# Explicit engine-queue ordering for the opening weight and activation stream, with finer first cuts, later LoRA weight loads and merge-bias loads on the sync queue

A Trainium2 kernel in Tile, reviewed for correctness before it was run.

## The reference

~~~python
import jax, jax.numpy as jnp
from jax import lax
import numpy as np
D_MODEL = 2048
BATCH = 1
SEQ = 256
DEPTH = 1
CHUNK = 64
D_BRANCH = D_MODEL // 2
HEAD_DIM = 64
RWKV_HEADS = D_BRANCH // HEAD_DIM
ATTN_HEADS = D_BRANCH // HEAD_DIM
LORA_DECAY = 64
LORA_ICLR = 64
DECAY_SCALE = 0.606531
PAST_CHUNKS = 8
PAST = PAST_CHUNKS * CHUNK
BAND = (PAST_CHUNKS + 1) * CHUNK
REL_CLIP = 256
N_BRANCH = 2
NORM_EPS = 1e-6
GN_EPS = 64e-5
IN_SIZES = (D_BRANCH,) * 8 + (D_MODEL,) * 2
D_IN = sum(IN_SIZES)
kernel_name = "hybrid_rwkv7_chunkattn_gated_block"
def _rms_norm(x, g):
    xf = x.astype(jnp.float32)
    y = xf * lax.rsqrt(jnp.mean(xf * xf, axis=-1, keepdims=True) + NORM_EPS)
    return (y * g.astype(jnp.float32)).astype(x.dtype)
def _shift(x):
    return jnp.pad(x, ((0, 0), (1, 0), (0, 0)))[:, :-1]
def _rwkv7_mixer(h, p_r, p_k, p_v, mu_rkv, mu_wa, w0, w1, w2, a0, a1, a2,
                 k_k, k_a, r_k, ln_x_g, ln_x_b):
    B, S, _ = h.shape
    H, N = RWKV_HEADS, HEAD_DIM
    f32 = jnp.float32
    r = p_r + (_shift(p_r) - p_r) * mu_rkv[0]
    k = p_k + (_shift(p_k) - p_k) * mu_rkv[1]
    v = p_v + (_shift(p_v) - p_v) * mu_rkv[2]
    dh = _shift(h) - h
    xw = h + dh * mu_wa[0]
    xa = h + dh * mu_wa[1]
    w = jnp.exp(-DECAY_SCALE * jax.nn.sigmoid((w0 + jnp.tanh(xw @ w1) @ w2).astype(f32)))
    a = jax.nn.sigmoid((a0 + (xa @ a1) @ a2).astype(f32))
    r = r.astype(f32)
    k = k.astype(f32)
    v = v.astype(f32)
    kk = (k * k_k.astype(f32)).reshape(B, S, H, N)
    kk = kk / jnp.maximum(jnp.sqrt(jnp.sum(kk * kk, axis=-1, keepdims=True)), 1e-12)
    k = k * (1.0 + (a - 1.0) * k_a.astype(f32))
    r4, k4, v4 = (t.reshape(B, S, H, N) for t in (r, k, v))
    w4, a4 = w.reshape(B, S, H, N), a.reshape(B, S, H, N)
    def step(state, inp):
        rt, wt, kt, vt, kkt, at = inp
        sa = jnp.einsum('bhvk,bhk->bhv', state, -kkt)
        state = (state * wt[:, :, None, :] + sa[..., None] * (kkt * at)[:, :, None, :]
                 + vt[..., :, None] * kt[..., None, :])
        yt = jnp.einsum('bhvk,bhk->bhv', state, rt)
        return state, yt
    seq_major = tuple(jnp.swapaxes(t, 0, 1) for t in (r4, w4, k4, v4, kk, a4))
    state0 = jnp.zeros((B, H, N, N), f32)
    _, y = lax.scan(step, state0, seq_major)
    y = jnp.swapaxes(y, 0, 1)
    mean = jnp.mean(y, axis=-1, keepdims=True)
    var = jnp.mean(jnp.square(y - mean), axis=-1, keepdims=True)
    y = ((y - mean) * lax.rsqrt(var + GN_EPS)).reshape(B, S, D_BRANCH)
    y = y * ln_x_g.astype(f32) + ln_x_b.astype(f32)
    bonus = jnp.sum(r4 * k4 * r_k.astype(f32), axis=-1, keepdims=True) * v4
    y = y + bonus.reshape(B, S, D_BRANCH)
    return y.astype(h.dtype)
def _chunk_band_attention(q, k, v, rel_bias):
    B, S, _ = q.shape
    H, Dh = ATTN_HEADS, HEAD_DIM
    n_chunks = S // CHUNK
    q = q.reshape(B, S, H, Dh) * (Dh ** -0.5)
    kp = jnp.pad(k.reshape(B, S, H, Dh), ((0, 0), (PAST, 0), (0, 0), (0, 0)))
    vp = jnp.pad(v.reshape(B, S, H, Dh), ((0, 0), (PAST, 0), (0, 0), (0, 0)))
    qi = jnp.arange(CHUNK)[:, None]
    kj = jnp.arange(BAND)[None, :]
    rel_idx = jnp.clip(qi - kj + PAST, -REL_CLIP, REL_CLIP) + REL_CLIP
    bias = rel_bias[:, rel_idx].astype(jnp.float32)
    key_offsets = jnp.arange(BAND) - PAST
    def one_chunk(c):
        start = c * CHUNK
        qc = lax.dynamic_slice_in_dim(q, start, CHUNK, axis=1)
        kc = lax.dynamic_slice_in_dim(kp, start, BAND, axis=1)
        vc = lax.dynamic_slice_in_dim(vp, start, BAND, axis=1)
        s = jnp.einsum('bqhd,bkhd->bhqk', qc, kc).astype(jnp.float32) + bias
        valid = (start + key_offsets) >= 0
        s = jnp.where(valid[None, None, None, :], s, jnp.float32(-1e30))
        p = jax.nn.softmax(s, axis=-1).astype(vc.dtype)
        return jnp.einsum('bhqk,bkhd->bqhd', p, vc)
    o = lax.map(one_chunk, jnp.arange(n_chunks))
    return jnp.moveaxis(o, 0, 1).reshape(B, S, H * Dh)
def setup_inputs(seed: int = 0) -> dict:
    key = jax.random.key(seed)
    ks = jax.random.split(key, 24)
    L, D, DB, H, N = DEPTH, D_MODEL, D_BRANCH, RWKV_HEADS, HEAD_DIM
    nrm = lambda k, shape, s: jax.random.normal(k, shape, jnp.float32) * s
    return {
        "x": nrm(ks[0], (BATCH, SEQ, D), 1.0),
        "pre_norm_g": 1.0 + nrm(ks[1], (L, D), 0.02),
        "post_norm_g": 1.0 + nrm(ks[2], (L, D), 0.02),
        "w_in": nrm(ks[3], (L, D, D_IN), D ** -0.5),
        "mu_rkv": jax.random.uniform(ks[4], (L, 3, DB), jnp.float32),
        "mu_wa": jax.random.uniform(ks[5], (L, 2, D), jnp.float32),
        "w0": -1.5 + nrm(ks[6], (L, DB), 1.0),
        "w1": nrm(ks[7], (L, D, LORA_DECAY), D ** -0.5),
        "w2": nrm(ks[8], (L, LORA_DECAY, DB), 0.5 * LORA_DECAY ** -0.5),
        "a0": nrm(ks[9], (L, DB), 0.3),
        "a1": nrm(ks[10], (L, D, LORA_ICLR), D ** -0.5),
        "a2": nrm(ks[11], (L, LORA_ICLR, DB), 0.5 * LORA_ICLR ** -0.5),
        "k_k": 0.85 + nrm(ks[12], (L, DB), 0.02),
        "k_a": 1.0 + nrm(ks[13], (L, DB), 0.02),
        "r_k": nrm(ks[14], (L, H, N), 0.1),
        "ln_x_g": 1.0 + nrm(ks[15], (L, DB), 0.02),
        "ln_x_b": nrm(ks[16], (L, DB), 0.02),
        "rel_bias": nrm(ks[17], (L, ATTN_HEADS, 2 * REL_CLIP + 1), 0.1),
        "w_branch_rwkv": nrm(ks[18], (L, DB, D), DB ** -0.5),
        "w_branch_attn": nrm(ks[19], (L, DB, D), DB ** -0.5),
        "b_merge": nrm(ks[20], (L, N_BRANCH, D), 0.1),
        "w_out": nrm(ks[21], (L, D, D), D ** -0.5),
    }
def reference(x, pre_norm_g, post_norm_g, w_in, mu_rkv, mu_wa, w0, w1, w2, a0, a1, a2,
              k_k, k_a, r_k, ln_x_g, ln_x_b, rel_bias, w_branch_rwkv, w_branch_attn,
              b_merge, w_out):
    split_points = np.cumsum(IN_SIZES)[:-1].tolist()
    for l in range(DEPTH):
        h = _rms_norm(x, pre_norm_g[l])
        proj = h @ w_in[l]
        p_r, p_k, p_v, z_r, q_a, k_a_att, v_a, z_a, m_r, m_a = jnp.split(
            proj, split_points, axis=-1)
        y_r = _rwkv7_mixer(h, p_r, p_k, p_v, mu_rkv[l], mu_wa[l], w0[l], w1[l], w2[l],
                           a0[l], a1[l], a2[l], k_k[l], k_a[l], r_k[l],
                           ln_x_g[l], ln_x_b[l]) * jax.nn.silu(z_r)
        y_a = _chunk_band_attention(q_a, k_a_att, v_a, rel_bias[l]) * jax.nn.silu(z_a)
        u_r = y_r @ w_branch_rwkv[l]
        u_a = y_a @ w_branch_attn[l]
        merged = (jax.nn.sigmoid(m_r + b_merge[l, 0]) * u_r
                  + jax.nn.sigmoid(m_a + b_merge[l, 1]) * u_a)
        o = merged @ w_out[l]
        x = x + _rms_norm(o, post_norm_g[l])
    return x
_first_inputs = setup_inputs
def setup_inputs(seed=0):
    import zlib
    import numpy as np
    out = dict(_first_inputs(seed))
    spreads = {}
    factors = {'post_norm_g': 11.184,
     'k_k': 63.073,
     'k_a': 3.233,
     'ln_x_g': 12.905,
     'ln_x_b': 12.687,
     'rel_bias': 17.086}
    for name, (base, spread) in spreads.items():
        noise = np.random.default_rng([zlib.crc32(name.encode()), seed]).standard_normal(out[name].shape)
        drawn = base * np.exp(spread * noise) if base else spread * noise
        out[name] = __import__('jax').numpy.asarray(drawn.astype(out[name].dtype))
    for name, factor in factors.items():
        out[name] = (out[name] * factor).astype(out[name].dtype)
    return out
_narrow_inputs = setup_inputs
def setup_inputs(seed=0):
    out = dict(_narrow_inputs(seed))
    wider = {'post_norm_g': 3.13, 'k_k': 8.6, 'ln_x_g': 3.29, 'ln_x_b': 3.29}
    for name, times in wider.items():
        mean = out[name].mean()
        out[name] = (mean + times * (out[name] - mean)).astype(out[name].dtype)
    return out
_drawn_inputs = setup_inputs
def setup_inputs(seed=0):
    import zlib
    import numpy as np
    out = dict(_drawn_inputs(seed))
    spreads = {}
    factors = {}
    for name, (base, spread) in spreads.items():
        noise = np.random.default_rng([zlib.crc32(name.encode()), seed]).standard_normal(out[name].shape)
        drawn = base * np.exp(spread * noise) if base else spread * noise
        out[name] = __import__('jax').numpy.asarray(drawn.astype(out[name].dtype))
    for name, factor in factors.items():
        out[name] = (out[name] * factor).astype(out[name].dtype)
    return out
~~~

## The kernel before

This version passed the check below.

Parts that the change does not touch are left out, as marked.

~~~python
from collections import deque
from contextlib import ExitStack
import concourse.bass as bass
import concourse.tile as tile
from concourse import mybir
from concourse.masks import make_identity
from concourse._compat import with_exitstack
F32 = mybir.dt.float32
F32R = mybir.dt.float32r
AF = mybir.ActivationFunctionType
ALU = mybir.AluOpType
AX = mybir.AxisListType
PSUM = bass.MemoryType.PSUM
DRAM = bass.MemoryType.DRAM
QF = 2
QB = 2
BQ = 2
BD = 1
NR = 3
NH = 4
NL = 4
ZI = 6
NWARM = 11
FIRST = ((0, 2), (2, 2))
ORDER = "q0 r2 v0 z0 v1 r6 r0 z2 q2 r4 q4 q6 z4 z6"
P = 128
D = 2048
DB = 1024
T = 256
C = 64
KT = D // P
KB = DB // P
DECAY = 0.606531
NORM_EPS = 1e-6
GN_EPS = 64e-5
V_PRE, V_MUW, V_MUA = 0, 16, 32
V_MUR, V_MUK, V_MUV = 48, 56, 64
V_A0, V_KK, V_KA, V_RK, V_LG, V_LB = 72, 80, 88, 96, 104, 112
NV = 120
H_A0, H_KA = 0, 8
O_R, O_K, O_V, O_ZR, O_Q, O_KA, O_VA, O_ZA, O_MR, O_MA = (
    0, 1024, 2048, 3072, 4096, 5120, 6144, 7168, 8192, 10240)
@with_exitstack
def kernel_body(ctx: ExitStack, tc, x, xt, vecs, w_in, wa1, w2, a2, w0, rel, w_br, w_ba, w_out, post_g, bm, out):
    nc = tc.nc
    PE, ACT, DVE, POOL = nc.tensor, nc.scalar, nc.vector, nc.gpsimd
    cp = ctx.enter_context(tc.tile_pool(name="cp", bufs=1))
    st = ctx.enter_context(tc.tile_pool(name="st", bufs=3))
    bg = ctx.enter_context(tc.tile_pool(name="bg", bufs=1))
    tp = ctx.enter_context(tc.tile_pool(name="tp", bufs=2))
    pm = ctx.enter_context(tc.tile_pool(name="pm", bufs=2, space=PSUM))
    ps = ctx.enter_context(tc.tile_pool(name="ps", bufs=4, space=PSUM))
    dr = ctx.enter_context(tc.tile_pool(name="dr", bufs=2, space=DRAM))
    def small(name):
        return ps.tile([P, 512], F32, tag="sm", name=name)
    def col(t, o):
        return t[:, o:o + 1]
    def split(h, l, src):
        ACT.activation(h, src, AF.Copy)
        DVE.tensor_tensor(l, src, h.bitcast(F32), op=ALU.subtract)
    def w_tile(nm):
        return st.tile([P, 4, 256], F32, tag="raw", name=f"raw_{nm}", bufs=NR)
    def w_load(src, k0, c0, nm):
        t = w_tile(nm)
        nc.sync.dma_start(t, src[k0 * P:(k0 + 4) * P, c0:c0 + 256].rearrange("(k p) c -> p k c", p=P))
        return t
    def wide_chunks(src, c0, nm):
        def load(g):
            t = w_tile(f"{nm}{g}")
            nc.sync.dma_start(t.rearrange("p k c -> p (k c)").rearrange("p (k c) -> p k c", k=2),
                              src[g * 256:(g + 1) * 256, c0:c0 + 512].rearrange("(k p) c -> p k c", p=P))
            return t
        return [lambda g=g: load(g) for g in range(src.shape[0] // 256)]
    def chunks(src, ktiles, c0, nm):
        return [lambda g=g: w_load(src, g * 4, c0, f"{nm}{g}") for g in range(ktiles // 4)]
    vt = cp.tile([P, NV], F32, name="vt")
    nc.scalar.dma_start(vt, vecs)
    raw8 = bg.tile([P, 8, 4, 256], F32, tag="hth", name="raw8")
    hn = []
    hr = [bg.tile([P, n, 2, T], F32R, tag=t, name=f"hr_{t}") for t, n in (("A", 8), ("yrl", 4), ("yrh", 4))]
    xT = [bg.tile([P, 8, T], F32, tag=t, name=f"xT_{t}") for t in ("UV", "R")]
    xs2 = bg.tile([P, 4, T], F32, tag="bon", name="xs2")
    warm = cp.tile([P, 2], F32, name="warm")
    DVE.memset(warm, 1.0)
    ACT.activation(warm[:, 0:1], warm[:, 1:2], AF.Sqrt)
    wo = tp.tile([P, P], F32, tag="kk", name="wo")
    DVE.memset(wo, 1.0)
    wp = small("wp")
    for n in range(NWARM):
        PE.matmul(wp[:, 0:P], wo, wo, start=True, stop=True)
    def h_raw(k):
        t = hr[0][:, k] if k < 8 else hr[1 + (k - 8) // 4][:, k % 4]
        return t[:, 0, :], t[:, 1, :]
    def h_norm(k):
        return hn[0][:, k]
    def first_raw(g):
        def f(wh, wl):
            xg = xT[g // 2][:, (g % 2) * 4:(g % 2) * 4 + 4, :]
            raw = raw8[:, 2 * g]
            for k, n in FIRST if g == 0 else ((0, 4),):
                rows = slice((4 * g + k) * P, (4 * g + k + n) * P)
                nc.sync.dma_start(xg[:, k:k + n, :], xt[rows, :].rearrange("(k p) t -> p k t", p=P))
                (nc.sync if g else nc.scalar).dma_start(raw[:, k:k + n, :], w_in[rows, O_K:O_K + 256].rearrange("(k p) c -> p k c", p=P))
            for k, n in FIRST if g == 0 else ((0, 4),):
                for i in range(k, k + n):
                    kk = 4 * g + i
                    hk = h_raw(kk)
                    ACT.activation(hk[0], xg[:, i, :], AF.Copy, scale=col(vt, V_PRE + kk))
                    DVE.scalar_tensor_tensor(hk[1], xg[:, i, :], col(vt, V_PRE + kk), hk[0].bitcast(F32),
                                             op0=ALU.mult, op1=ALU.subtract)
                split(wh[:, k:k + n, :], wl[:, k:k + n, :], raw[:, k:k + n, :])
        f.whole = True
        return f
    def second_raw(g):
        def f(wh, wl):
            raw = raw8[:, 2 * g + 1]
            nc.sync.dma_start(raw, w_in[g * 512:(g + 1) * 512, O_R:O_R + 256].rearrange("(k p) c -> p k c", p=P))
            split(wh, wl, raw)
            xg = xT[g // 2][:, (g % 2) * 4:(g % 2) * 4 + 4, :]
            if g == 0:
                tc.keep_in_program_order(ACT.activation(xs2, xg, AF.Square))
            else:
                sq = bg.tile([P, 4, T], F32, tag=("v", "s", "v")[g - 1], name=f"xsq{g}")
                ACT.activation(sq, xg, AF.Square)
                DVE.tensor_tensor(xs2, xs2, sq, op=ALU.add)
            if g > 1:
                lora_weights(g - 2)
        f.whole = True
        return f
    ident = cp.tile([P, P], F32, name="ident")
    make_identity(nc, ident)
    rones = tp.tile([P, 2, T], F32, tag="zs", name="rones", bufs=1)
    ones = rones[:, 1, 0:P]
    POOL.memset(ones, 1.0)
    onesb = cp.tile([P, P], F32, name="onesb")
    POOL.memset(onesb, 0.0)
    POOL.memset(onesb[0:64, 0:64], 1.0)
    POOL.memset(onesb[64:128, 64:128], 1.0)
    onesr = cp.tile([P, P], F32R, name="onesr")
    DVE.tensor_copy(onesr, onesb)
    cen = cp.tile([P, P], F32, name="cen")
    DVE.scalar_tensor_tensor(cen, onesb, -1.0 / 64.0, ident, op0=ALU.mult, op1=ALU.add)
    eps = cp.tile([P, 3], F32, name="eps")
# ... lines 144 to 146 left out
    cum = cp.tile([P, 2, 65], F32, name="cum")
# ... lines 148 to 154 left out
    msk = cp.tile([P, 2, C], F32, name="msk")
    mtmp = tp.tile([P, 2, C], F32, tag="ta", name="mtmp")
# ... lines 157 to 160 left out
    m16 = cp.tile([P, C], F32, name="m16")
    POOL.memset(m16, 0.0)
    mt2 = tp.tile([P, C], F32, tag="ta", name="mt2")
# ... lines 164 to 171 left out
    om = cp.tile([P, 24], F32, name="om")
    DVE.tensor_scalar(om, vt[:, V_MUR:V_MUR + 24], -1.0, 1.0, op0=ALU.mult, op1=ALU.add)
    hv = cp.tile([P, 16], F32, name="hv")
    for o, v in ((H_A0, V_A0), (H_KA, V_KA)):
        DVE.tensor_scalar_mul(hv[:, o:o + 8], vt[:, v:v + 8], 0.5)
    side, back = deque(), deque()
    def step(d, n):
        while n > 0 and d:
            try:
                next(d[0])
# ... lines 182 to 194 left out
    plan = []
    def product(nm, raws, act, token_major, done=None, quota=1, before=None, wide=False, first=False):
        plan.append(dict(nm=nm, raws=raws, act=act, tm=token_major, done=done, quota=quota, before=before, wide=wide, first=first))
    def project(nm, c0, done, token_major=False, quota=1, **kw):
        product(nm, chunks(w_in, KT, c0, nm), kw.pop("act", h_norm), token_major, done, quota, **kw)
    def matmuls(acc, q, m, kk, k, wh, wl, first, last):
        a = q["act"](kk)
        ms = slice(m * P, (m + 1) * P)
        o = acc[:, m, 0:256]
        pair = not isinstance(a, tuple)
        if q["wide"]:
            wh, wl = (t.rearrange("p k c -> p (k c)").rearrange("p (k c) -> p k c", k=2) for t in (wh, wl))
# ... lines 207 to 216 left out
    def run_plan():
        steps = [(q, g) for g in range(4) for q in plan[:2]] + [(q, g) for q in plan[2:] for g in range(len(q["raws"]))]
        parts = {}
        def prepare(n):
            q, g = steps[n]
            if q is plan[-1] and g == len(q["raws"]) - 1:
                wh = bg.tile([P, 4, 256], F32R, tag="v", name="wh_last")
                wl = bg.tile([P, 4, 256], F32R, tag="bon", name="wl_last")
            else:
                wh, wl = (st.tile([P, 4, 256], F32R, tag=t, name=f"{t}_{q['nm']}{g}", bufs=n) for t, n in (("wh", NH), ("wl", NL)))
# ... lines 227 to 233 left out
        for n, (q, g) in enumerate(steps):
# ... lines 235 to 237 left out
            if g == 0:
# ... lines 239 to 242 left out
                else:
                    q["acc"] = pm.tile([P, 2, 512], F32, tag="mm", name=f"acc_{q['nm']}")
            acc = q["acc"]
            ng = len(q["raws"])
            if q is plan[-1]:
                if g == ng - 1:
                    for m in range(2):
                        o = acc if not m else small("acc_last").unsqueeze(1).to_broadcast([P, 2, 512])
                        for kk in range(4 * ng):
                            matmuls(o, q, m, kk, kk % 4, *parts[n - ng + 1 + kk // 4], kk == 0, kk == 4 * ng - 1)
                        q["done"](o, m)
            elif q["wide"]:
                for m in range(2):
                    for k in range(2):
                        kk = 2 * g + k
                        matmuls(acc, q, m, kk, k, *parts[n], kk == 0, kk == 2 * ng - 1)
            else:
                if isinstance(q["act"](0), tuple) or q["tm"]:
                    cuts = [range(k, k + i) for k, i in FIRST] if n == 0 else (range(4),)
                else:
                    cuts = ()
                    wh, wl = parts[n]
                    for low in range(2):
                        for m in range(2):
                            for k in range(4):
                                a = q["act"](4 * g + k)
                                ms = slice(m * P, (m + 1) * P)
                                if low:
                                    PE.matmul(acc[:, m, 0:256], wl[:, k, ms], a[:, 0, :], start=False, stop=g == ng - 1 and k == 3)
                                else:
                                    PE.matmul(acc[:, m, :], wh[:, k, ms], a.rearrange("p n t -> p (n t)"), start=g == 0 and k == 0, stop=False)
                for ks in cuts:
                    for m in range(2):
                        for k in ks:
                            kk = 4 * g + k
                            one = q["first"]
                            matmuls(acc, q, m, kk, k, *parts[n], kk == 0 and (m == 0 or not one), kk == 4 * ng - 1 and (m == 1 or not one))
            if q is not plan[-1]:
                pump(q["quota"])
                if g == ng - 1 and q["done"]:
                    q["done"](acc)
    rbc = rones[:, 0, :]
    rb2 = rbc.unsqueeze(1).to_broadcast([P, 2, T])
    def norm_factor():
        DVE.tensor_tensor(xs2[:, 0:2, :], xs2[:, 0:2, :], xs2[:, 2:4, :], op=ALU.add)
        DVE.tensor_tensor(xs2[:, 0, :], xs2[:, 0, :], xs2[:, 1, :], op=ALU.add)
        pb = small("rb")
        PE.matmul(pb[:, :T], ones, xs2[:, 0, :], start=True, stop=True)
        ACT.activation(rbc, pb[:, :T], AF.Sqrt, scale=1.0 / D, bias=eps[:, 0:1])
        DVE.reciprocal(rbc, rbc)
    def normalise():
        hn.append(bg.tile([P, KT, 2, T], F32R, tag="hth", name="hn"))
        for g in range(4):
            xg = xT[g // 2][:, (g % 2) * 4:(g % 2) * 4 + 4, :]
            hg = hn[0][:, 4 * g:4 * g + 4]
            for i in range(4):
                DVE.scalar_tensor_tensor(xg[:, i, :], xg[:, i, :], col(vt, V_PRE + 4 * g + i), rbc, op0=ALU.mult, op1=ALU.mult)
            split(hg[:, :, 0, :], hg[:, :, 1, :], xg)
            yield
        RA.append(bg.tile([P, 2 * DB], F32, tag="R", name="RA"))
        nc.sync.dma_start(RA[0][64:128, DB:2 * DB], a2)
        POOL.memset(RA[0][0:64, DB:2 * DB], 0.0)
    def take(out, acc, raw=False):
        if raw:
            DVE.tensor_tensor(out, acc[:, :, 0:256], rb2, op=ALU.mult)
        else:
            ACT.activation(out, acc[:, :, 256:512], AF.Copy)
            DVE.tensor_tensor(out, acc[:, :, 0:256], out, op=ALU.add)
    w2e = bg.tile([65, DB], F32, tag="w2", name="w2e")
    RA = []
    zw = cp.tile([65, T], F32, name="zw")
    za = cp.tile([P, T], F32, name="za")
    POOL.memset(za[0:64, :], 0.0)
    POOL.memset(zw[64:65, :], 1.0)
    lab = []
    def lora_weights(q):
        if not q:
            ab = bg.tile([P, 8, 256], F32, tag="AB1", name="lab0")
            lab.extend((ab[:, 0:4], ab[:, 4:8]))
        else:
            lab.extend(bg.tile([P, 4, 256], F32, tag=t, name=f"lab_{t}") for t in ("Y", "s"))
        for g in (2 * q, 2 * q + 1):
            nc.sync.dma_start(lab[g][:, :, 0:128], wa1[g * 512:(g + 1) * 512, :].rearrange("(k p) c -> p k c", p=P))
    def lora_raw(g):
        def f(wh, wl):
            ab = lab[g]
            for n, o in ((0, V_MUW), (1, V_MUA)):
                mu = vt[:, o + 4 * g:o + 4 * g + 4].unsqueeze(2).to_broadcast([P, 4, 64])
                DVE.tensor_tensor(ab[:, :, 128 + 64 * n:192 + 64 * n], ab[:, :, 64 * n:64 * n + 64], mu, op=ALU.mult)
            split(wh, wl, ab)
        f.whole = True
        return f
    def lora_done(acc):
        sh = tp.tile([P, 2, T + 1], F32, tag="xs", name="lsh", bufs=2)
        POOL.memset(sh[:, :, 0:1], 0.0)
        take(sh[:, :, 1:T + 1], acc, True)
        t = tp.tile([P, T], F32, tag="ta", name="lz")
        DVE.tensor_tensor(t, sh[:, 0, 1:T + 1], sh[:, 1, 1:T + 1], op=ALU.subtract)
        DVE.tensor_tensor(t[0:64], t[0:64], sh[0:64, 1, 0:T], op=ALU.add)
        DVE.tensor_tensor(za[64:128], t[64:128], sh[64:128, 1, 0:T], op=ALU.add)
        ACT.activation(zw[0:64, :], t[0:64], AF.Tanh)
    yrt = []
    def yr(j):
        return yrt[0][:, j] if j < 4 else yrt[j // 2 - 1][:, j % 2]
    G = [None, None]
    HS = (slice(0, 64), slice(64, 128))
    SB = cp.tile([P, 4, 2, C], F32, name="SB")
    POOL.memset(SB, 0.0)
    def group_new(g):
        d = {}
        d["AB"] = [bg.tile([P, 2, 4, 4, C], F32, tag=(("AB0", "AB1"), ("yrl", "yrh"))[g][q], name=f"AB{g}{q}") for q in range(2)]
        d["v"] = bg.tile([P, 4, T], F32, tag="v", name=f"v{g}")
        d["bon"] = bg.tile([P, 4, T], F32, tag="bon", name=f"bon{g}")
        d["f"] = bg.tile([P, 4, 4], F32, tag="f", name=f"f{g}", bufs=2)
        d["s"] = bg.tile([P, 2, 512], F32, tag="s", name=f"s{g}")
        d["k"], d["r"] = {}, {}
        return d
    def group_decay(g):
        d = G[g]
        for i in range(2):
            p = small(f"lw{g}{i}")
            PE.matmul(p, zw[0:65, i * P:(i + 1) * P], w2e[0:65, g * 512:(g + 1) * 512], start=True, stop=True)
            ACT.activation(d["s"][:, i, :], p, AF.Tanh, scale=0.5)
            DVE.tensor_scalar(d["s"][:, i, :], d["s"][:, i, :], 0.5, 0.5, op0=ALU.mult, op1=ALU.add)
            yield
    def head_sums(sq, nm):
        hi, lo = (tp.tile([P, 2, T], F32R, tag="ta", name=f"{nm}{n}") for n in "hl")
        split(hi, lo, sq)
        p = small(nm)
        for n, t in enumerate((hi, lo)):
            PE.matmul(p, onesr, t.rearrange("p m t -> p (m t)"), start=n == 0, stop=n == 1)
        return p
    def duo_front(j0):
        g = j0 // 4
# ... lines 377 to 380 left out
        if "A" not in d:
            d["A"] = bg.tile([P, 2, 4, 4, 2, C], F32, tag="A", name=f"A{g}")
            d["UV"] = bg.tile([P, 2, 4, 4, C], F32, tag="UV", name=f"UV{g}")
# ... lines 384 to 386 left out
        def ab(n, hs=slice(0, P)):
            return AB[hs, :, :, n, :].rearrange("p j c t -> p (j c) t")
        def ch(t, hs=slice(0, P)):
            return t[hs].rearrange("p j (c t) -> p (j c) t", c=4)
        sq = tp.tile([P, 2, T], F32, tag="kk", name=f"sq{j0}")
        for m in range(2):
            ACT.activation(sq[:, m, :], k[:, m, :], AF.Square, scale=col(vt, V_KK + j0 + m))
        pn = head_sums(sq, f"pn{j0}")
        rn = tp.tile([P, 2, T], F32, tag="rn", name=f"rn{j0}", bufs=1)
        ACT.activation(rn.rearrange("p m t -> p (m t)"), pn, AF.Sqrt)
        yield
        pp = tp.tile([P, 8, 65], F32, tag="pp", name=f"pp{j0}")
        iv = tp.tile([P, 8, C], F32, tag="iv", name=f"iv{j0}", bufs=1)
        ta = tp.tile([P, 2, T], F32, tag="ta", name=f"ta{j0}")
# ... lines 401 to 416 left out
        fr = tp.tile([P, 8], F32, tag="fr", name=f"fr{j0}")
# ... lines 418 to 423 left out
        kk = tp.tile([P, 2, T], F32, tag="kk", name=f"kk{j0}")
# ... lines 425 to 465 left out
    def group_back(g):
        d = G[g]
        AB, A, UV = d["AB"], d["A"], d["UV"]
        Au = A.rearrange("p h j c a t -> p h (j c) a t")
        nb = dr.tile([2, 4, 16, 16, 16], F32, tag="nb", name=f"nb{g}")
        rb = dr.tile([2, 4, 16, 16, 16], F32, tag="rb", name=f"rb{g}")
# ... lines 472 to 475 left out
        N = tp.tile([P, 16, 16], F32, tag="Z2", name=f"N{g}", bufs=3)
        nc.sync.dma_start(N.rearrange("p i j -> p (i j)"), nb.rearrange("h b u i j -> (h b u) (i j)"))
        S = tp.tile([P, 16, 16], F32, tag="Z2", name=f"S{g}", bufs=3)
        pr = tp.tile([P, 256], F32, tag="kk", name=f"pr{g}")
        POOL.memset(S, 0.0)
        POOL.memset(S.rearrange("p i j -> p (i j)")[:, 0:256:17], 1.0)
        R = RA[0][:, 0:DB].rearrange("p (u t) -> p u t", u=16)
# ... lines 483 to 501 left out
        for q in range(2):
            Tj = tp.tile([P, 8, C], F32, tag="pp", name=f"T{g}{q}")
# ... lines 504 to 509 left out
        for q in range(2):
            Zt[q] = tp.tile([P, 8, C], F32, tag="W", name=f"Z{g}{q}", bufs=2)
# ... lines 512 to 517 left out
        for q in range(2):
            DVE.tensor_tensor(Rq[q], p2[q].rearrange("p (u t) -> p u t", u=8), Rq[q], op=ALU.add)
            T2 = tp.tile([P, 8, 32], F32, tag="Z2", name=f"T2{g}{q}", bufs=3)
# ... lines 521 to 526 left out
        for q in range(2):
            Z2 = tp.tile([P, 8, 32], F32, tag="Z2", name=f"Z2{g}{q}", bufs=3)
# ... lines 529 to 540 left out
        for c in range(3):
            BTs.append(tp.tile([P, 4, P], F32, tag="BT", name=f"BT{g}{c}", bufs=3))
# ... lines 543 to 547 left out
        Y = bg.tile([P, 4, 4, C], F32, tag=("Y", "v")[g], name=f"Y{g}")
        d["Y"] = Y
        for c in range(4):
# ... lines 551 to 558 left out
            W = tp.tile([P, 4, C], F32, tag="W", name=f"W{g}{c}", bufs=2)
# ... lines 560 to 569 left out
            for jj in range(4):
                for h in range(2):
                    if c:
                        PE.matmul(py[HS[h], jj * C:(jj + 1) * C], SB[:, jj, h, :], AB[jj // 2][:, jj % 2, c, 1, :], start=jj == 0, stop=False)
            if c < 3:
                pg = small(f"pg{g}{c}")
                for jj in range(4):
                    for h in range(2):
                        PE.matmul(pg[HS[h], jj * C:(jj + 1) * C], BTs[c][:, jj, HS[h]], UV[:, h, jj, c, :], start=True, stop=True)
            for jj in range(4):
                for h in range(2):
                    PE.matmul(py[HS[h], jj * C:(jj + 1) * C], UV[:, h, jj, c, :], A[:, h, jj, c, 1, :], start=jj == 0 and not c, stop=jj == 3)
            if c < 3:
                pgv = pg[:, 0:256].rearrange("p (j t) -> p j t", j=4)
                for h in range(2):
                    fb = d["f"][HS[h], :, c].unsqueeze(2).to_broadcast([C, 4, C])
                    src = pgv[HS[h]]
                    sh = SB[HS[h], :, h, :]
                    if c:
                        DVE.tensor_tensor(sh, src, sh, op=ALU.add)
                        src = sh
                    DVE.tensor_tensor(sh, src, fb, op=ALU.mult)
            ACT.activation(Y[:, :, c, :], py[:, 0:256].rearrange("p (j t) -> p j t", j=4), AF.Copy)
            yield
        Yf = Y.rearrange("p j c t -> p j (c t)")
        for q in range(2):
            sq = tp.tile([P, 2, T], F32, tag="kk", name=f"ysq{g}{q}")
            ACT.activation(sq, Yf[:, 2 * q:2 * q + 2, :], AF.Square, scale=0.125)
            pvr = small(f"pvr{g}{q}")
            for m in range(2):
                PE.matmul(pvr[:, m * T:(m + 1) * T], onesb, sq[:, m, :], start=True, stop=True)
            rs = tp.tile([P, 2, T], F32, tag="pp", name=f"rs{g}{q}")
            ACT.activation(rs.rearrange("p m t -> p (m t)"), pvr, AF.Sqrt, bias=eps[:, 1:2])
            d[f"rs{q}"] = rs
        yield
        for q in range(2):
            for m in range(2):
# ... lines 607 to 609 left out
                DVE.reciprocal(rs, rs)
                DVE.scalar_tensor_tensor(Yf[:, jj, :], Yf[:, jj, :], col(vt, V_LG + j), rs, op0=ALU.mult, op1=ALU.mult)
                yield
                DVE.scalar_tensor_tensor(Yf[:, jj, :], Yf[:, jj, :], col(vt, V_LB + j), d["bon"][:, jj, :], op0=ALU.add, op1=ALU.add)
                yield
        d["ready"] = True
    def rkv(j0, what):
        g = j0 // 4
        d = G[g]
        q0 = j0 % 4
        def done(acc):
            nmk = "rkv"[what]
            xs = tp.tile([P, 2, T + 1], F32, tag="xs", name=f"xs{nmk}{j0}", bufs=2)
            POOL.memset(xs[:, :, 0:1], 0.0)
# ... lines 624 to 626 left out
            else:
                dst = tp.tile([P, 2, T], F32, tag=nmk, name=f"{nmk}{j0}")
                d[nmk][q0] = dst
            for m in range(2):
                j = j0 + m
                ACT.activation(dst[:, m, :], xs[:, m, 1:T + 1], AF.Copy, scale=col(om, 8 * what + j))
                DVE.scalar_tensor_tensor(dst[:, m, :], xs[:, m, 0:T], col(vt, V_MUR + 8 * what + j), dst[:, m, :], op0=ALU.mult, op1=ALU.add)
            if what == 2:
                side.append(duo_front(j0))
        return done
    kept = []
    def r0_done(acc):
        norm_factor()
        side.append(normalise())
        G[0] = group_new(0)
        nc.sync.dma_start(w2e[0:64, :], w2)
        nc.sync.dma_start(w2e[64:65, :], w0)
        rkv(0, 1)(kept[0])
        rkv(0, 0)(acc)
    product("k0", [first_raw(q) for q in range(4)], h_raw, False, kept.append, first=True)
    product("r0", [second_raw(q) for q in range(4)], h_raw, False, r0_done, first=True)
    project("v0", O_V, lambda acc: rkv(0, 2)(acc), act=h_raw, quota=0)
    def lora_end(acc):
        lora_done(acc)
        side.insert(0, group_decay(0))
    product("lora", [lora_raw(q) for q in range(4)], h_raw, False, lora_end)
    def project_rkv(j0):
        def fresh():
            if j0 == 4:
                G[1] = group_new(1)
                side.append(group_decay(1))
        project(f"k{j0}", O_K + j0 * P, lambda acc: rkv(j0, 1)(acc), quota=QF, before=fresh, act=h_raw if j0 == 2 else h_norm)
        project(f"r{j0}", O_R + j0 * P, lambda acc: rkv(j0, 0)(acc), quota=QF)
        project(f"v{j0}", O_V + j0 * P, lambda acc: rkv(j0, 2)(acc), quota=QF)
    def z_gate(acc, nm, z):
        take(z, acc)
        th = tp.tile([P, 2, T], F32, tag="ta", name=f"th{nm}")
        ACT.activation(th, z, AF.Tanh, scale=0.5)
        DVE.scalar_tensor_tensor(z, th, 1.0, z, op0=ALU.add, op1=ALU.mult)
        return z
    def gate(j0, z):
        y = G[j0 // 4]["Y"].rearrange("p j c t -> p j (c t)")[:, j0 % 4:j0 % 4 + 2, :]
        DVE.scalar_tensor_tensor(z, y, 0.5, z, op0=ALU.mult, op1=ALU.mult)
        hl = yrt[0][:, j0:j0 + 2] if j0 < 4 else yrt[j0 // 2 - 1]
        split(hl[:, :, 0, :], hl[:, :, 1, :], z)
        yield
    def project_zr(j0):
        def done(acc):
            if not yrt:
                yrt.extend(bg.tile([P, n, 2, T], F32R, tag=t, name=f"yr_{t}") for t, n in (("AB1", 4), ("w2", 2), ("s", 2)))
            z = tp.tile([P, 2, T], F32, tag="iv" if j0 == ZI else "xs", name=f"zr{j0}", bufs=1 if j0 == ZI else 2)
# ... lines 678 to 680 left out
            else:
                back.append(gate(j0, z))
        project(f"zr{j0}", O_ZR + j0 * P, done, quota=QB)
    va = []
    def project_va(n):
        def done(acc):
            ACT.activation(va[0][:, n * 512:(n + 1) * 512], acc[:, 0, :], AF.Copy)
            DVE.tensor_copy(va[1][:, n * 512:(n + 1) * 512], acc[:, 1, :])
        def first_va():
            t = bg.tile([P, 2, DB], F32, tag="AB0", name="va")
            va.extend((t[:, 0, :], t[:, 1, :]))
        product(f"va{n}", wide_chunks(w_in, O_VA + n * 512, f"va{n}"), h_norm, True, done, quota=QB, before=None if n else first_va, wide=True)
    ya = []
    def attend(j0, q, k, z):
        E = bg.tile([P, 4, T], F32, tag=("Y", "bon")[j0 // 2 % 2], name=f"E{j0}")
# ... lines 696 to 700 left out
        for m in range(2):
            j = j0 + m
            pS = [small(f"pS{j}{h}") for h in range(2)]
            for h in range(2):
                PE.matmul(pS[h][:, 0:128], q[HS[h], m, 0:128], k[HS[h], m, 0:128], start=True, stop=True)
            for h in range(2):
                PE.matmul(pS[h][:, 128:384], q[HS[h], m, 128:256], k[HS[h], m, :], start=True, stop=True)
            S = att[0][:, 2 * m:2 * m + 2, :]
            mx = tp.tile([P, 4, 3], F32, tag="mx", name=f"mx{j}")
# ... lines 710 to 713 left out
            for n, cs in enumerate(spans):
                DVE.tensor_reduce(mx[:, 2 * n:2 * n + 2, 0], S[:, :, cs], axis=AX.X, op=ALU.max, negate=True)
            yield
        for m in range(2):
# ... lines 718 to 726 left out
        for m in range(2):
            S = att[0][:, 2 * m:2 * m + 2, :]
# ... lines 729 to 735 left out
        for m in range(2):
            for n, c0, c1 in ((0, 0, 256), (1, 256, 384)):
                for h in range(2):
                    vc = slice((2 * (j0 + m) + h) * C, (2 * (j0 + m) + h + 1) * C)
                    PE.matmul(po[m][HS[h], 128 * n:256], va[n][:, vc], att[1][:, 2 * m + h, c0:c1], start=not n, stop=bool(n))
        yield
        for m in range(2):
            j = j0 + m
            yg = tp.tile([P, T], F32, tag="rn", name=f"ya{j}", bufs=1)
            DVE.scalar_tensor_tensor(yg, po[m][:, :T], 0.5, z[:, m, :], op0=ALU.mult, op1=ALU.mult)
            split(ya[j // 4][:, j % 4, 0, :], ya[j // 4][:, j % 4, 1, :], yg)
        yield
    tiles = {j0: {} for j0 in range(0, 8, 2)}
    def place(n):
        while not att:
            step(back, 1)
        return late[0][:, n]
    late = []
    def got(j0, **kw):
# ... lines 755 to 759 left out
    def project_qk(j0):
        def done(what, tag):
            def f(acc):
                if j0 < 4:
                    t = tp.tile([P, 2, T], F32, tag=tag, name=f"a{what}{j0}")
# ... lines 765 to 767 left out
                got(j0, **{what: t})
            return f
        project(f"q{j0}", O_Q + j0 * P, done("q", "k"), quota=QB)
        project(f"ak{j0}", O_KA + j0 * P, done("k", "r"), quota=QB)
    def project_za(j0):
        def done(acc):
            if j0 < 4:
                z = tp.tile([P, 2, T], F32, tag="BT" if j0 else "zs", name=f"za{j0}", bufs=3 if j0 else 1)
            else:
                z = place(2 + j0 // 2)
            got(j0, z=z_gate(acc, f"a{j0}", z))
        project(f"za{j0}", O_ZA + j0 * P, done, quota=QB)
    later = []
    att = []
    def start_att():
        late.append(bg.tile([P, 6, 2, T], F32, tag="A", name="late"))
        att.extend(bg.tile([P, 4, 384], F32, tag=t, name=f"att_{t}") for t in ("yrl", "yrh"))
        ya.extend(bg.tile([P, 4, 2, T], F32R, tag=t, name=f"ya_{t}") for t in ("UV", "R"))
# ... lines 786 to 790 left out
    project_rkv(6)
    for what in ORDER.split():
        {"z": project_za, "v": project_va, "q": project_qk, "r": project_zr}[what[0]](int(what[1]))
    mg = []
    def start_merge():
        drain()
        mg.append(bg.tile([P, KT, T], F32R, tag="A", name="mgh"))
        mg.extend(bg.tile([P, KB, T], F32R, tag=t, name=f"mgl_{t}") for t in ("AB0", "yrl"))
    def turn_merged(c, t):
        for i in range(2):
            pm_t = small(f"tm{c}{i}")
            for u in range(2):
                for m in range(2):
                    PE.transpose(pm_t[:, u * T + m * P:u * T + (m + 1) * P], t[:, m, (2 * i + u) * P:(2 * i + u + 1) * P], ident)
            j = 4 * c + 2 * i
            split(mg[0][:, j:j + 2, :], mg[1 + j // 8][:, j % 8:j % 8 + 2, :], pm_t.rearrange("p (u t) -> p u t", u=2))
            yield
    for c in range(4):
        ts = {}
        def load_bias(w, c=c, ts=ts):
            def f():
                if not (c or w):
                    start_merge()
                bb = tp.tile([P, 512], F32, tag="bb", name=f"bb{w}{c}")
                ts["b"] = bb
                nc.scalar.dma_start(bb, bm[w * D + c * 512:w * D + (c + 1) * 512].partition_broadcast(P))
                if not w:
                    if c % 2:
                        ts[0], ts[1] = (bg.tile([P, 2, 512], F32, tag=t, name=f"g{c}_{t}") for t in ("Y", "bon"))
                    else:
                        g = bg.tile([P, 2, 2, 512], F32, tag="yrh", name=f"g{c}")
                        ts[0], ts[1] = g[:, 0], g[:, 1]
            return f
        def dm(w, c=c, ts=ts):
            def f(acc):
                t = ts[w]
                DVE.tensor_tensor(t, acc, ts["b"].unsqueeze(1).to_broadcast([P, 2, 512]), op=ALU.add)
                ACT.activation(t, t, AF.Tanh, scale=0.5)
            return f
        def du(w, c=c, ts=ts):
            def f(acc):
                DVE.scalar_tensor_tensor(ts[w], ts[w], 1.0, acc, op0=ALU.add, op1=ALU.mult)
                if w:
                    DVE.tensor_tensor(ts[0], ts[0], ts[1], op=ALU.add)
                    back.append(turn_merged(c, ts[0]))
            return f
        def wide(nm, src, k0, act, done, before=None):
            product(nm, wide_chunks(src, k0, nm), act, True, done, before=before, wide=True)
        wide(f"mr{c}", w_in, O_MR + c * 512, h_norm, dm(0), load_bias(0))
        wide(f"ma{c}", w_in, O_MA + c * 512, h_norm, dm(1), load_bias(1))
        wide(f"ur{c}", w_br, c * 512, yr, du(0))
        wide(f"ua{c}", w_ba, c * 512, lambda k: ya[k // 4][:, k % 4], du(1))
    fin = {}
    def start_out():
        fin["x"] = [bg.tile([P, D], F32, tag=t, name=f"xr_{t}") for t in ("yrh", "AB1")]
        fin["og"] = bg.tile([P, 2, D], F32, tag="hth", name="og")
        fin["gb"] = bg.tile([P, D], F32, tag="UV", name="gb")
        fin["so"] = cp.tile([P, 2, 5], F32, name="so")
        fin["sv"] = cp.tile([P, 2, 3], F32, name="sv")
        nc.scalar.dma_start(fin["gb"], post_g.partition_broadcast(P))
        for i in range(2):
            nc.scalar.dma_start(fin["x"][i], x[i * P:(i + 1) * P, :])
    def out_part(acc, cs, n, i):
        jk = tp.tile([P, 512], F32, tag="kk", name=f"jk{n}{i}")
        ACT.activation(jk[:, 0:cs.stop - cs.start], acc, AF.Square, accum_out=fin["so"][:, i, n:n + 1])
        DVE.tensor_tensor(fin["og"][:, i, cs], acc, fin["gb"][:, cs], op=ALU.mult)
    def out_last(acc, i):
        sv, og, xr, cs = fin["sv"][:, i, :], fin["og"], fin["x"][i], slice(1792, 2048)
        jk = tp.tile([P, 512], F32, tag="kk", name=f"jk4{i}")
        ACT.activation(jk[:, 0:256], acc[:, i, 0:256], AF.Square, accum_out=fin["so"][:, i, 4:5])
        ACT.activation(sv[:, 1:2], fin["so"][:, i, 4:5], AF.Sqrt, scale=1.0 / D, bias=sv[:, 0:1])
        DVE.tensor_tensor(og[:, i, cs], acc[:, i, 0:256], fin["gb"][:, cs], op=ALU.mult)
        DVE.reciprocal(sv[:, 2:3], sv[:, 1:2])
        cuts = [(0, 256), (256, 768), (768, 1280), (1280, 1792), (1792, 2048)]
        for n, (c0, c1) in enumerate(cuts):
            cs = slice(c0, c1)
            if n == 2 and i == 1:
                ACT.activation(og[:, i, cs], og[:, i, cs], AF.Copy, scale=sv[:, 2:3])
                POOL.tensor_tensor(xr[:, cs], og[:, i, cs], xr[:, cs], op=ALU.add)
            else:
# ... lines 871 to 873 left out
        for n, (c0, c1) in enumerate(cuts):
            (nc.sync, nc.scalar)[n % 2].dma_start(out[i * P:(i + 1) * P, c0:c1], xr[:, c0:c1])
    def wide_done(n):
        def f(acc):
            for i in range(2):
                out_part(acc[:, i, :], slice(n * 512, (n + 1) * 512), n, i)
        return f
    def out_done(acc):
        for i in range(2):
# ... lines 883 to 886 left out
    def mg_act(k):
        return mg[0][:, k, :], mg[1 + k // 8][:, k % 8, :]
    for n in range(3):
        product(f"o{n}", wide_chunks(w_out, n * 512, f"o{n}"), mg_act, True, wide_done(n), before=None if n else start_out, wide=True)
    product("o3", chunks(w_out, KT, 1536, "o3"), mg_act, True, out_done)
    product("o4", chunks(w_out, KT, 1792, "o4"), mg_act, True, out_last)
    run_plan()
def kernel(**inputs):
# ... lines 895 to 914 left out
    for n, v in arrays.items():
        ins[n + "_d"] = v
        args.append(nc.dram_tensor(n + "_d", v.shape, F32, kind="ExternalInput").ap())
    out = nc.dram_tensor("out_d", (T, D), F32, kind="ExternalOutput").ap()
# ... lines 919 to 923 left out
~~~

## The change

The change aims to start the first matmuls sooner and keep the opening loads in a chosen order. The first group of input and weight rows is cut into one, one and two k-tiles. A helper `queue` links chosen instructions of one engine with NoSync edges, so that the scheduler issues them in the order written. The LoRA weight loads move out of the `r0` stream and sit between the loads of `v0`, and the merge-bias loads move from the scalar queue to the sync queue, held in program order.

~~~diff
--- before.py
+++ after.py
@@ -20,9 +20,9 @@
 NH = 4
 NL = 4
 ZI = 6
 NWARM = 11
-FIRST = ((0, 2), (2, 2))
+FIRST = ((0, 1), (1, 1), (2, 2))
 ORDER = "q0 r2 v0 z0 v1 r6 r0 z2 q2 r4 q4 q6 z4 z6"
 P = 128
 D = 2048
 DB = 1024
@@ -54,11 +54,19 @@
     def small(name):
         return ps.tile([P, 512], F32, tag="sm", name=name)
     def col(t, o):
         return t[:, o:o + 1]
-    def split(h, l, src):
-        ACT.activation(h, src, AF.Copy)
-        DVE.tensor_tensor(l, src, h.bitcast(F32), op=ALU.subtract)
+    ahead = {}
+    def queue(ins, go=True):
+        e = ins.ins.engine
+        if go and e in ahead:
+            tc.add_manual_dep(ins.ins, ahead[e].name, mybir.DependencyInfo(
+                mybir.DependencyClass.NoSync, mybir.DependencyReason.DATA), reason="queue")
+        if go:
+            ahead[e] = ins.ins
+    def split(h, l, src, go=False):
+        queue(ACT.activation(h, src, AF.Copy), go)
+        queue(DVE.tensor_tensor(l, src, h.bitcast(F32), op=ALU.subtract), go)
     def w_tile(nm):
         return st.tile([P, 4, 256], F32, tag="raw", name=f"raw_{nm}", bufs=NR)
     def w_load(src, k0, c0, nm):
         t = w_tile(nm)
@@ -98,34 +106,32 @@
             xg = xT[g // 2][:, (g % 2) * 4:(g % 2) * 4 + 4, :]
             raw = raw8[:, 2 * g]
             for k, n in FIRST if g == 0 else ((0, 4),):
                 rows = slice((4 * g + k) * P, (4 * g + k + n) * P)
-                nc.sync.dma_start(xg[:, k:k + n, :], xt[rows, :].rearrange("(k p) t -> p k t", p=P))
-                (nc.sync if g else nc.scalar).dma_start(raw[:, k:k + n, :], w_in[rows, O_K:O_K + 256].rearrange("(k p) c -> p k c", p=P))
+                queue(nc.sync.dma_start(xg[:, k:k + n, :], xt[rows, :].rearrange("(k p) t -> p k t", p=P)))
+                queue((nc.sync if g else nc.scalar).dma_start(raw[:, k:k + n, :], w_in[rows, O_K:O_K + 256].rearrange("(k p) c -> p k c", p=P)))
             for k, n in FIRST if g == 0 else ((0, 4),):
                 for i in range(k, k + n):
                     kk = 4 * g + i
                     hk = h_raw(kk)
-                    ACT.activation(hk[0], xg[:, i, :], AF.Copy, scale=col(vt, V_PRE + kk))
-                    DVE.scalar_tensor_tensor(hk[1], xg[:, i, :], col(vt, V_PRE + kk), hk[0].bitcast(F32),
-                                             op0=ALU.mult, op1=ALU.subtract)
-                split(wh[:, k:k + n, :], wl[:, k:k + n, :], raw[:, k:k + n, :])
+                    queue(ACT.activation(hk[0], xg[:, i, :], AF.Copy, scale=col(vt, V_PRE + kk)), not g)
+                    queue(DVE.scalar_tensor_tensor(hk[1], xg[:, i, :], col(vt, V_PRE + kk), hk[0].bitcast(F32),
+                                                   op0=ALU.mult, op1=ALU.subtract), not g)
+                split(wh[:, k:k + n, :], wl[:, k:k + n, :], raw[:, k:k + n, :], not g)
         f.whole = True
         return f
     def second_raw(g):
         def f(wh, wl):
             raw = raw8[:, 2 * g + 1]
-            nc.sync.dma_start(raw, w_in[g * 512:(g + 1) * 512, O_R:O_R + 256].rearrange("(k p) c -> p k c", p=P))
-            split(wh, wl, raw)
+            queue(nc.sync.dma_start(raw, w_in[g * 512:(g + 1) * 512, O_R:O_R + 256].rearrange("(k p) c -> p k c", p=P)))
+            split(wh, wl, raw, not g)
             xg = xT[g // 2][:, (g % 2) * 4:(g % 2) * 4 + 4, :]
             if g == 0:
-                tc.keep_in_program_order(ACT.activation(xs2, xg, AF.Square))
+                queue(ACT.activation(xs2, xg, AF.Square))
             else:
                 sq = bg.tile([P, 4, T], F32, tag=("v", "s", "v")[g - 1], name=f"xsq{g}")
                 ACT.activation(sq, xg, AF.Square)
                 DVE.tensor_tensor(xs2, xs2, sq, op=ALU.add)
-            if g > 1:
-                lora_weights(g - 2)
         f.whole = True
         return f
     ident = cp.tile([P, P], F32, name="ident")
     make_identity(nc, ident)
@@ -321,9 +327,9 @@
             lab.extend((ab[:, 0:4], ab[:, 4:8]))
         else:
             lab.extend(bg.tile([P, 4, 256], F32, tag=t, name=f"lab_{t}") for t in ("Y", "s"))
         for g in (2 * q, 2 * q + 1):
-            nc.sync.dma_start(lab[g][:, :, 0:128], wa1[g * 512:(g + 1) * 512, :].rearrange("(k p) c -> p k c", p=P))
+            queue(nc.sync.dma_start(lab[g][:, :, 0:128], wa1[g * 512:(g + 1) * 512, :].rearrange("(k p) c -> p k c", p=P)))
     def lora_raw(g):
         def f(wh, wl):
             ab = lab[g]
             for n, o in ((0, V_MUW), (1, V_MUA)):
@@ -644,9 +650,17 @@
         rkv(0, 1)(kept[0])
         rkv(0, 0)(acc)
     product("k0", [first_raw(q) for q in range(4)], h_raw, False, kept.append, first=True)
     product("r0", [second_raw(q) for q in range(4)], h_raw, False, r0_done, first=True)
-    project("v0", O_V, lambda acc: rkv(0, 2)(acc), act=h_raw, quota=0)
+    def v0_raw(g):
+        def f():
+            t = w_tile(f"v0{g}")
+            queue(nc.sync.dma_start(t, w_in[g * 512:(g + 1) * 512, O_V:O_V + 256].rearrange("(k p) c -> p k c", p=P)))
+            if g in (1, 2):
+                lora_weights(g - 1)
+            return t
+        return f
+    product("v0", [v0_raw(g) for g in range(4)], h_raw, False, lambda acc: rkv(0, 2)(acc), quota=0)
     def lora_end(acc):
         lora_done(acc)
         side.insert(0, group_decay(0))
     product("lora", [lora_raw(q) for q in range(4)], h_raw, False, lora_end)
@@ -812,9 +826,9 @@
                 if not (c or w):
                     start_merge()
                 bb = tp.tile([P, 512], F32, tag="bb", name=f"bb{w}{c}")
                 ts["b"] = bb
-                nc.scalar.dma_start(bb, bm[w * D + c * 512:w * D + (c + 1) * 512].partition_broadcast(P))
+                tc.keep_in_program_order(nc.sync.dma_start(bb, bm[w * D + c * 512:w * D + (c + 1) * 512].partition_broadcast(P)))
                 if not w:
                     if c % 2:
                         ts[0], ts[1] = (bg.tile([P, 2, 512], F32, tag=t, name=f"g{c}_{t}") for t in ("Y", "bon"))
                     else:
~~~

## The check

The check is the build for the chip, then a run in the instruction-level simulator with its race detector on. The run must end, and the outputs must be finite and agree with the reference within bounds. The ways it can end:

A. it passes
B. a data race: two accesses to the same memory (SBUF, PSUM or DRAM) that nothing orders, a PSUM bank conflict among them
C. a semaphore race: a wait that different increments can meet, or an increment or clear that is not ordered with a wait and can change what the wait sees
D. deadlock or hang: instructions wait on each other for ever, whether the build finds the cycle, the simulator stops, or the run times out
E. NaN or inf turns up in an output or on the way
F. wrong values: finite, but they differ from the reference by more than the check allows
G. a read of memory that was never written or still holds another tile's data, or an access out of bounds
H. the build refuses the kernel: no space, an operand or instruction that the hardware rules do not allow, or a check of the builder such as low-precision accumulation
I. the chip stops the program with an error

## The review, before the run

**Direction and effect of the new edges.** `queue` calls `tc.add_manual_dep(ins.ins, ahead[e].name, ...)` with the later instruction first and the earlier one's name second. That makes the later instruction follow the earlier, the same sense as `issue_after`. Every link joins two instructions of one engine in trace order, so the links alone cannot form a cycle. No linked neighbours share data:
- Sync neighbours write disjoint slices or different tiles.
- On ACT the last scalar `dma_start` writes `raw[:, 2:4]`, while the next activation reads `xg[:, 0]`.
- On DVE each `hk[1]` op and the following `split` touch different tiles.

A NoSync edge therefore never stands in for a needed semaphore. Tile still derives DMA-to-ACT and ACT-to-DVE waits from accesses.

**Slot deadlock through the sync chain (least trusted place).** The new tail of the chain is v0 load 0, load 1, `lab[0]`, `lab[1]`, load 2, `lab[2]`, `lab[3]`, load 3.
- The first three `raw` loads fit `NR = 3`.
- Load 3 waits for the split of load 0, which needs a `wh` slot of `NH = 4`. That slot is freed by an earlier k0/r0 matmul, and nothing there waits on a later chain member.
- `lab0` takes tag "AB1" and `lab_Y` takes "Y"; neither tag has an earlier user.
- `lab_s` takes "s" after `xsq2`. That tile is freed by one DVE add into `xs2`, which depends only on loads already ahead in the chain.

**Order within the tags after the move.** `group_new(0)` may call `tile()` for "AB1" and "s" before `lora_weights` does, but slots go by first write.
- `d["s"]` is first written in `group_decay(0)`, queued by `lora_end`, after every `lora_raw` has been traced.
- "Y" is next written in `group_back`.
- `d["AB"][1]` is written by `duo_front`, whose first instance is appended only when v0 is done, after `lab0` was loaded. The visible shapes suggest that first instance uses "AB0", and this order is as it was before.

**LoRA data present in time.** `v0_raw(1)` calls `lora_weights(0)` and `v0_raw(2)` calls `lora_weights(1)`. These give `lab[0..1]` and `lab[2..3]`, each once. All v0 steps are prepared before `lora_raw(0)`, so `lab[g]` exists. The DMA fills columns 0:128 and DVE fills 128:256 before `split` reads them all.

**New v0 loader.** Rows `g * 512:(g + 1) * 512` and columns `O_V:O_V + 256` equal the old `w_load(src, g * 4, ...)`. It has no `whole` attribute and returns its tile, as the old lambda did.

**FIRST = ((0, 1), (1, 1), (2, 2)).** Loads, splits and `cuts` all read the same tuple, and it covers k 0 to 3 once. A one-tile slice stays `[P, 1, 256]` on both sides. For `first=True`, start is set only at kk 0, m 0, and stop only at kk 15, m 1. The m 1 columns have clear written-bits at their first matmul and overwrite. Per-element accumulation order is unchanged, so numerics do not move.

**Square into `xs2`.** It now depends on three x loads instead of two. It is queued after the ACT split of r0 group 0, which waits only on sync loads that nothing on ACT blocks.

**Merge bias on sync.** "bb" has two slots. The load for `mr{c}` waits for `dm(0)` of c-1 and the one for `ma{c}` for `dm(1)` of c-1, both traced earlier. Weight loads ahead of it wait on `raw` slots, then `wh` slots, then matmuls. With three `raw` and four `wh` buffers, a load up to six steps ahead depends only on matmuls before the current step. None of these needs the new bias. Holding later loads behind it costs time but closes no cycle. The broadcast source is a plain HWDGE copy, legal on sync as on scalar.

**Capacity.** No tile, tag or buffer count is added, so SBUF and PSUM use is unchanged. `split` with the default `go=False` only reads the engine and adds no edge.

The remaining doubt is how strictly `keep_in_program_order` binds a DMA, and the omitted look-ahead lines in `run_plan`.

Chances: A 87, B 2, C 1, D 5, E 0.5, F 1, G 1, H 2, I 0.5.
Forecast: A

## The result

The version passed the check. It also gave the right result on a Trainium2 chip.

## Which parts matter

Each of these was run through the same check:

- the change without its part at lines 117 to 127 (from `nc.sync.dma_start(raw, w_in[g * 512:(g + 1) * 512, O_R:O_R + 256].rear`) of the kernel before: passed the check
- the change without its part at lines 648 to 816 (from `project("v0", O_V, lambda acc: rkv(0, 2)(acc), act=h_raw, quota=0)`) of the kernel before: was refused by the build ("IndexError: list index out of range /   line 899, in kernel_body: run_plan() /   line 242, in run_plan: prepare(ready)")

## Why

**Result.** The version passed the check and gave the right result on a chip. Two runs with a part left out narrow down what matters.

**The moved LoRA loads.** The change deletes `lora_weights(g - 2)` from `second_raw` and adds `lora_weights(g - 1)` for `g in (1, 2)` in `v0_raw`. These two calls fill `lab[0]` to `lab[3]`. All v0 steps precede the lora steps in the plan, so `ab = lab[g]` finds its entry.

The run without lines 648 to 816 has neither call, and the build stopped with "IndexError: list index out of range" under `prepare(ready)`. That fits `lab[g]` on an empty list, though the printed trace ends at `prepare`.

The run without lines 117 to 127 keeps both pairs of calls and passed. By the code, the second pair loads the same rows into `lab[0]` to `lab[3]` again, and the extra tiles appended to `lab` are never written. That run also shows that the r0 links are not needed to pass.

**Direction of the links.** `tc.add_manual_dep(ins.ins, ahead[e].name, ...)` makes the later instruction follow the one recorded before it, always on one engine and in trace order. Swapping the two arguments would place v0 load 0 behind v0 load 3. Load 0 writes the first of these `raw` tiles and load 3 the fourth, and slots of one tag go by first write in trace order, so load 3 also stays behind load 0, and the two would wait on each other (not run).

**Slots along the chain.** On ACT and DVE only group 0 is linked (`not g`). That covers the first two steps, k0 and r0 of group 0, which take two of the `NH = 4` and `NL = 4` slots. No ACT or DVE link therefore meets a slot wait for `wh` or `wl`.

On sync, the k0 and r0 loads write slices of `raw8` and of the two `xT` tiles. The slot waits come later:
- v0 load 3 needs the tile of v0 load 0 split. The first v0 step is step 8 counted from 0, and it reuses the `wh` slot of step 4, k0 group 2. All sync loads behind that step's matmuls stand earlier in the chain; `vt` and the group 0 k0 weights come on the scalar queue.
- `lab_s` follows `xsq2` on tag "s". That tile is read by a DVE add whose data come only from x loads earlier in the chain.

**Tags "AB1" and "s".** `group_new(0)` may create tiles of these tags early, but slots go by first write. `d["s"]` is written in `group_decay`, queued by `lora_end`. `duo_front` is appended only when v0 is done, after the v0 loader has traced the `lab` loads.

**Synchronisation.** The links are `NoSync` and carry no wait. They join instructions that touch different tiles or disjoint slices, so they replace no semaphore. Data waits still come from Tile's record of accesses.

**Finer cuts.** `FIRST = ((0, 1), (1, 1), (2, 2))` drives the loads, the splits and the matmul cuts alike, and covers k-tiles 0 to 3 once. Start is given only at `kk == 0` with `m == 0` when `first` is set. If both m halves lie in one bank, which the left-out lines 239 to 242 decide, the m 1 columns then meet clear written-bits and overwrite, as the PSUM page of the Trainium skill describes. A start given again at a later cut would have cleared the bits of a running sum (not run).

**Not settled.** The merge-bias move lies in the same left-out range that the build refused, so no run isolates it. The look-ahead lines of `run_plan` and the body of `matmuls` are only partly printed.

## On a chip

The version was also right on a Trainium2 chip, but nothing shown says how many runs that was. A link without a semaphore gives issue order only, and the VectorE page of the Trainium skill reports stale same-engine reads on silicon when a reader directly follows its writer with no semaphore between them. The data waits added by Tile must therefore remain, which rests on that page and on the code.

## The review in hindsight

The forecast was right. The step "All v0 steps are prepared before `lora_raw(0)`, so `lab[g]` exists" found the dependency that the refused run exposes: with the new v0 loader missing, nothing fills `lab`.

The step on the sync chain also held, since it named v0 load 3 and `lab_s` as the places that wait on slots and traced both back to work that waits on nothing later in the chain. It could have been firmer. Links on ACT and DVE exist only for group 0 and take two of four `wh` and `wl` slots, which closes that side by count.

The bias paragraph's limit of "six steps ahead" rested on buffer counts without the look-ahead code, and no run isolates it. The review did name the look-ahead as a remaining doubt.

## What to carry to other kernels

When a call that fills a shared list is moved from one loader to another, count its calls and confirm that each entry exists before the first index into it; the run without the new loader was refused by the build for want of this. For added issue-order links, check that the later instruction follows the earlier, then find each linked load that also waits on a slot and trace that slot's release and check that it needs nothing behind that load in the chain. A link without synchronisation must not stand in for a data wait: the VectorE page of the Trainium skill shows that engine order alone does not make a read safe.
